# Winograd MLP weight sums: T3 formed by an accumulating GpSimd DMA, with re-signed sums and unrolled MLP chunks

A Trainium2 kernel in raw Bass, reviewed for correctness before it was run.

## The reference

~~~python
import math
import jax, jax.numpy as jnp
from jax import lax
import numpy as np
D_MODEL = 2048
BATCH = 1
SEQ = 256
DEPTH = 2
CHUNK = 64
MIX_WIDTH = D_MODEL
EPS = 1e-6
HEAD_DIM_A = 64
N_HEADS_A = (MIX_WIDTH // 2) // HEAD_DIM_A
N_KV_A = 4
GROUP_A = N_HEADS_A // N_KV_A
WINDOW = 128
WINDOW_CHUNKS = WINDOW // CHUNK
Q_BLOCK = 128
HIST = WINDOW_CHUNKS * CHUNK
KEY_SPAN = Q_BLOCK + HIST
NUM_BUCKETS = 32
MAX_DISTANCE = 128
LRU_WIDTH = MIX_WIDTH // 2
LRU_BLOCKS = 16
LRU_BLOCK_DIM = LRU_WIDTH // LRU_BLOCKS
CONV_WIDTH = 4
LRU_C = 8.0
HEAD_DIM_C = 128
N_HEADS_C = MIX_WIDTH // HEAD_DIM_C
SB_BLOCK = 128
D_FF = 4 * D_MODEL
Q_COLS = N_HEADS_A * HEAD_DIM_A
KV_COLS = N_KV_A * HEAD_DIM_A
OFF_K = Q_COLS
OFF_V = OFF_K + KV_COLS
OFF_X = OFF_V + KV_COLS
OFF_G = OFF_X + LRU_WIDTH
EVEN_IN = OFF_G + LRU_WIDTH
ODD_IN = 3 * MIX_WIDTH
N_EVEN = (DEPTH + 1) // 2
N_ODD = DEPTH // 2
kernel_name = "chunk_causal_hybrid_swa_rglru_stickbreak"
def rms_norm(x, g):
    x32 = x.astype(jnp.float32)
    y = x32 * lax.rsqrt(jnp.mean(x32 * x32, axis=-1, keepdims=True) + EPS)
    return (y * g.astype(jnp.float32)).astype(x.dtype)
def t5_bucket(rel):
    half = NUM_BUCKETS // 2
    ret = jnp.where(rel > 0, half, 0)
    n = jnp.abs(rel)
    max_exact = half // 2
    nf = jnp.maximum(n, 1).astype(jnp.float32)
    large = max_exact + (jnp.log(nf / max_exact) / math.log(MAX_DISTANCE / max_exact)
                         * (half - max_exact)).astype(jnp.int32)
    large = jnp.minimum(large, half - 1)
    return ret + jnp.where(n < max_exact, n, large)
def swa_sink_attention(q, k, v, sinks, rel_bias):
    B, S = q.shape[0], q.shape[1]
    nb = S // Q_BLOCK
    qb = q.reshape(B, nb, Q_BLOCK, N_KV_A, GROUP_A, HEAD_DIM_A)
    kidx = jnp.arange(nb)[:, None] * Q_BLOCK + jnp.arange(KEY_SPAN)[None, :]
    kp = jnp.pad(k, ((0, 0), (HIST, 0), (0, 0), (0, 0)))
    vp = jnp.pad(v, ((0, 0), (HIST, 0), (0, 0), (0, 0)))
    kb = jnp.take(kp, kidx, axis=1)
    vb = jnp.take(vp, kidx, axis=1)
    logits = jnp.einsum('bnqhgd,bnshd->bnhgqs', qb, kb,
                        preferred_element_type=jnp.float32) * (HEAD_DIM_A ** -0.5)
    qi = jnp.arange(Q_BLOCK)
    sj = jnp.arange(KEY_SPAN)
    rel = (sj[None, :] - HIST) - qi[:, None]
    bias = rel_bias[t5_bucket(rel)].astype(jnp.float32)
    bias = bias.transpose(2, 0, 1).reshape(N_KV_A, GROUP_A, Q_BLOCK, KEY_SPAN)
    q_chunk = qi // CHUNK
    k_chunk = (sj - HIST) // CHUNK
    in_window = (k_chunk[None, :] <= q_chunk[:, None]) & \
                (k_chunk[None, :] >= q_chunk[:, None] - WINDOW_CHUNKS)
    valid = in_window[None] & ((kidx - HIST) >= 0)[:, None, :]
    logits = jnp.where(valid[None, :, None, None], logits + bias, -jnp.inf)
    sink = sinks.astype(jnp.float32).reshape(N_KV_A, GROUP_A)[None, None, :, :, None, None]
    m = jnp.maximum(jnp.max(logits, axis=-1, keepdims=True), sink)
    p = jnp.exp(logits - m)
    denom = jnp.sum(p, axis=-1, keepdims=True) + jnp.exp(sink - m)
    w = (p / denom).astype(v.dtype)
    out = jnp.einsum('bnhgqs,bnshd->bnqhgd', w, vb)
    return out.reshape(B, S, N_HEADS_A * HEAD_DIM_A)
def rg_lru_branch(xb, gb, conv_w, conv_b, gate_a_w, gate_a_b, gate_x_w, gate_x_b, lru_lambda):
    B, S, C = xb.shape
    xc = lax.conv_general_dilated(xb, conv_w[:, None, :], window_strides=(1,),
                                  padding=[(CONV_WIDTH - 1, 0)],
                                  dimension_numbers=('NWC', 'WIO', 'NWC'),
                                  feature_group_count=C) + conv_b
    xh = xc.reshape(B, S, LRU_BLOCKS, LRU_BLOCK_DIM)
    r = jax.nn.sigmoid((jnp.einsum('bshi,hij->bshj', xh, gate_a_w).reshape(B, S, C)
                        + gate_a_b).astype(jnp.float32))
    i = jax.nn.sigmoid((jnp.einsum('bshi,hij->bshj', xh, gate_x_w).reshape(B, S, C)
                        + gate_x_b).astype(jnp.float32))
    log_a = -LRU_C * r * jax.nn.softplus(-lru_lambda.astype(jnp.float32))
    a = jnp.exp(log_a)
    u = jnp.sqrt(-jnp.expm1(2.0 * log_a)) * (i * xc.astype(jnp.float32))
    def combine(left, right):
        a1, b1 = left
        a2, b2 = right
        return a1 * a2, a2 * b1 + b2
    _, h = lax.associative_scan(combine, (a, u), axis=1)
    y = jax.nn.gelu(gb.astype(jnp.float32), approximate=True) * h
    return y.astype(xb.dtype)
def stick_breaking_attention(q, k, v):
    B, S, H, D = q.shape
    nb = S // SB_BLOCK
    kpos = jnp.arange(S)
    qblocks = q.reshape(B, nb, SB_BLOCK, H, D).transpose(1, 0, 3, 2, 4)
    def one_block(args):
        bi, qb = args
        z = jnp.einsum('bhqd,bshd->bhqs', qb, k,
                       preferred_element_type=jnp.float32) * (HEAD_DIM_C ** -0.5)
        qpos = bi * SB_BLOCK + jnp.arange(SB_BLOCK)
        before = kpos[None, :] < qpos[:, None]
        log_keep = jnp.where(before, jax.nn.log_sigmoid(-z), 0.0)
        stick = lax.cumsum(log_keep, axis=3, reverse=True) - log_keep
        w = jnp.where(before, jnp.exp(jax.nn.log_sigmoid(z) + stick), 0.0)
        return jnp.einsum('bhqs,bshd->bqhd', w.astype(v.dtype), v)
    out = lax.map(one_block, (jnp.arange(nb), qblocks))
    return out.transpose(1, 0, 2, 3, 4).reshape(B, S, H * D)
def even_mixer(hn, w_in, conv_w, conv_b, gate_a_w, gate_a_b, gate_x_w, gate_x_b,
               lru_lambda, sinks, w_out, rel_bias):
    B, S, _ = hn.shape
    proj = hn @ w_in
    q = proj[..., :OFF_K].reshape(B, S, N_HEADS_A, HEAD_DIM_A)
    k = proj[..., OFF_K:OFF_V].reshape(B, S, N_KV_A, HEAD_DIM_A)
    v = proj[..., OFF_V:OFF_X].reshape(B, S, N_KV_A, HEAD_DIM_A)
    xb = proj[..., OFF_X:OFF_G]
    gb = proj[..., OFF_G:]
    y_a = swa_sink_attention(q, k, v, sinks, rel_bias)
    y_b = rg_lru_branch(xb, gb, conv_w, conv_b, gate_a_w, gate_a_b, gate_x_w, gate_x_b, lru_lambda)
    return jnp.concatenate([y_a, y_b], axis=-1) @ w_out
def odd_mixer(hn, w_in, w_out):
    B, S, _ = hn.shape
    proj = (hn @ w_in).reshape(B, S, 3, N_HEADS_C, HEAD_DIM_C)
    y = stick_breaking_attention(proj[:, :, 0], proj[:, :, 1], proj[:, :, 2])
    return y @ w_out
def squared_relu_mlp(hn, w_up, w_down):
    return jnp.square(jax.nn.relu(hn @ w_up)) @ w_down
def setup_inputs(seed: int = 0) -> dict:
    key = jax.random.key(seed)
    ks = jax.random.split(key, 20)
    f = jnp.float32
    def nrm(k, shape, scale):
        return jax.random.normal(k, shape, f) * scale
    x = nrm(ks[0], (BATCH, SEQ, D_MODEL), 1.0)
    rel_bias = nrm(ks[1], (NUM_BUCKETS, N_HEADS_A), 0.5)
    norm_mix = 1.0 + nrm(ks[2], (DEPTH, D_MODEL), 0.02)
    even_w_in = nrm(ks[3], (N_EVEN, D_MODEL, EVEN_IN), D_MODEL ** -0.5)
    even_conv_w = nrm(ks[4], (N_EVEN, CONV_WIDTH, LRU_WIDTH), CONV_WIDTH ** -0.5)
    even_conv_b = nrm(ks[5], (N_EVEN, LRU_WIDTH), 0.02)
    even_gate_a_w = nrm(ks[6], (N_EVEN, LRU_BLOCKS, LRU_BLOCK_DIM, LRU_BLOCK_DIM), LRU_BLOCK_DIM ** -0.5)
    even_gate_a_b = nrm(ks[7], (N_EVEN, LRU_WIDTH), 0.02)
    even_gate_x_w = nrm(ks[8], (N_EVEN, LRU_BLOCKS, LRU_BLOCK_DIM, LRU_BLOCK_DIM), LRU_BLOCK_DIM ** -0.5)
    even_gate_x_b = nrm(ks[9], (N_EVEN, LRU_WIDTH), 0.02)
    a_c = jax.random.uniform(ks[10], (N_EVEN, LRU_WIDTH), f, 0.9, 0.999)
    a0 = a_c ** (1.0 / LRU_C)
    even_lru_lambda = jnp.log(a0) - jnp.log1p(-a0)
    even_sinks = nrm(ks[11], (N_EVEN, N_HEADS_A), 0.5)
    even_w_out = nrm(ks[12], (N_EVEN, MIX_WIDTH, D_MODEL), MIX_WIDTH ** -0.5)
    odd_w_in = nrm(ks[13], (N_ODD, D_MODEL, ODD_IN), D_MODEL ** -0.5)
    odd_w_out = nrm(ks[14], (N_ODD, MIX_WIDTH, D_MODEL), MIX_WIDTH ** -0.5)
    norm_mlp = 1.0 + nrm(ks[15], (DEPTH, D_MODEL), 0.02)
    w_up = nrm(ks[16], (DEPTH, D_MODEL, D_FF), D_MODEL ** -0.5)
    w_down = nrm(ks[17], (DEPTH, D_FF, D_MODEL), D_FF ** -0.5)
    final_norm = 1.0 + nrm(ks[18], (D_MODEL,), 0.02)
    return {"x": x, "rel_bias": rel_bias, "norm_mix": norm_mix,
            "even_w_in": even_w_in, "even_conv_w": even_conv_w, "even_conv_b": even_conv_b,
            "even_gate_a_w": even_gate_a_w, "even_gate_a_b": even_gate_a_b,
            "even_gate_x_w": even_gate_x_w, "even_gate_x_b": even_gate_x_b,
            "even_lru_lambda": even_lru_lambda, "even_sinks": even_sinks,
            "even_w_out": even_w_out, "odd_w_in": odd_w_in, "odd_w_out": odd_w_out,
            "norm_mlp": norm_mlp, "w_up": w_up, "w_down": w_down, "final_norm": final_norm}
def reference(x, rel_bias, norm_mix, even_w_in, even_conv_w, even_conv_b,
              even_gate_a_w, even_gate_a_b, even_gate_x_w, even_gate_x_b,
              even_lru_lambda, even_sinks, even_w_out, odd_w_in, odd_w_out,
              norm_mlp, w_up, w_down, final_norm):
    h = x
    for layer in range(DEPTH):
        j = layer // 2
        hn = rms_norm(h, norm_mix[layer])
        if layer % 2 == 0:
            mix = even_mixer(hn, even_w_in[j], even_conv_w[j], even_conv_b[j],
                             even_gate_a_w[j], even_gate_a_b[j], even_gate_x_w[j],
                             even_gate_x_b[j], even_lru_lambda[j], even_sinks[j],
                             even_w_out[j], rel_bias)
        else:
            mix = odd_mixer(hn, odd_w_in[j], odd_w_out[j])
        h = h + mix
        h = h + squared_relu_mlp(rms_norm(h, norm_mlp[layer]), w_up[layer], w_down[layer])
    return rms_norm(h, final_norm)
_drawn_inputs = setup_inputs
def setup_inputs(seed=0):
    import zlib
    import numpy as np
    out = dict(_drawn_inputs(seed))
    spreads = {}
    factors = {'norm_mix': 4.237,
     'even_gate_a_b': 8.0,
     'even_gate_x_b': 8.0,
     'even_sinks': 64.0,
     'final_norm': 8.167,
     'norm_mlp': 6.668}
    for name, (base, spread) in spreads.items():
        noise = np.random.default_rng([zlib.crc32(name.encode()), seed]).standard_normal(out[name].shape)
        drawn = base * np.exp(spread * noise) if base else spread * noise
        out[name] = __import__('jax').numpy.asarray(drawn.astype(out[name].dtype))
    for name, factor in factors.items():
        out[name] = (out[name] * factor).astype(out[name].dtype)
    return out
~~~

## The kernel before

This version passed the check below.

Parts that the change does not touch are left out, as marked.

~~~python
import math
from contextlib import ExitStack
from dataclasses import dataclass
import numpy as np
import concourse.bass as bass
from concourse import mybir
F32 = mybir.dt.float32
F32R = mybir.dt.float32r
BF16 = mybir.dt.bfloat16
ALU = mybir.AluOpType
ACT = mybir.ActivationFunctionType
AX_X = mybir.AxisListType.X
P = 128
EPS = 1e-6
NEG = -1e30
LRU_C = 8.0
STICK = 3 * P + 2
KT = 16
GC = 256
SUB_KT = 4
MIX = 12 * 1024 + 520
AHEAD = 3
RAW_SLOTS = 4
SPLIT_SLOTS = 4
SWA_FIRST = (13, 23, 33, 45)
SWA_BIAS, SWA_MAX, SWA_EXP, SWA_NORM, SWA_TR, SWA_TRCOPY, SWA_AV, SWA_OUT = 1, 1, (3, 4, 6), 6, 8, 8, 9, 9
LRU_CONV = ((29, 29), (33, 33), (37, 38), (42, 42))
LRU_GATES = (32, 36, 44, 50)
LRU_SIGMOID = (33, 38, 44, 51)
LRU_TANH = (34, 39, 46, 53)
LRU_SQRT = (35, 39, 46, 54)
LRU_SCAN = (36, 39, 47, 54)
LRU_OUT = (45, 51, 58, 58)
LRU_OUT_LO = 2
LRU_LAMBDA = 12
# ... lines 36 to 68 left out
def build(nc, x, rel_bias, norm_mix, even_w_in, even_conv_w, even_conv_b, even_gate_a_w, even_gate_a_b,
          even_gate_x_w, even_gate_x_b, even_lru_lambda, even_sinks, even_w_out, odd_w_in, odd_w_out,
          norm_mlp, w_up, w_down, final_norm, out):
    _, S, D = x.shape
    TB = S // P
    NF = D // P
    DFF = w_up.shape[2]
    CHUNKS = DFF // D
    NB, HA = rel_bias.shape
    LW = even_conv_w.shape[2]
    NL = LW // P
    REL = 3 * P
# ... lines 81 to 83 left out
    EVEN_IN_COLS = [2 * 512, 0, 512, 3 * 512, 4 * 512, 5 * 512, 6 * 512]
    ODD_IN_COLS = [2 * D + 512 * i for i in range(4)] + [c + 512 * i for i in range(4) for c in (D, 0)]
    Q_EVEN_IN = 0
    Q_EVEN_OUT = Q_EVEN_IN + len(EVEN_IN_COLS)
    Q_MLP0 = Q_EVEN_OUT + 4
    Q_ODD_IN = Q_MLP0 + 8 * CHUNKS
    Q_ODD_OUT = Q_ODD_IN + len(ODD_IN_COLS)
    Q_MLP1 = Q_ODD_OUT + 4
    Q_END = Q_MLP1 + 8 * CHUNKS
    ctx = ExitStack()
    with ctx:
        def sb(name, shape, dt=F32):
            return ctx.enter_context(nc.sbuf_tensor(name, shape, dt))
        def sem(name):
            return ctx.enter_context(nc.semaphore(name))
# ... lines 99 to 123 left out
        with nc.sbuf_tensor("mix", [P, MIX], F32) as mix:
# ... lines 125 to 133 left out
        psum = ctx.enter_context(nc.psum_tensor("psum", [P, 8, 512], F32))
# ... lines 135 to 175 left out
        rel_dram = nc.dram_tensor("rel_dram", [HA, REL], F32, kind="Internal").ap()
        G_MIX, G_MLP, G_FIN = (0, 16), (32, 48), 64
        C_W, C_B, C_BA, C_BX, C_LAM = 0, 4 * NL, 5 * NL, 6 * NL, 7 * NL
        LAST_NORM = 4
# ... lines 180 to 220 left out
        vdup_done = sem("vdup_done")
        swa_qk, swa_soft, swa_exp, swa_r, swa_p = sem("swa_qk"), sem("swa_soft"), sem("swa_exp"), sem("swa_r"), sem("swa_p")
        swa_tr, swa_pt, swa_av, swa_hi = sem("swa_tr"), sem("swa_pt"), sem("swa_av"), sem("swa_hi")
        swa_lg, swa_p_last = sem("swa_lg"), sem("swa_p_last")
        lru_xc, lru_gate, lru_act, lru_tanh, lru_a, lru_sqrt, lru_gx = (
            sem("lru_xc"), sem("lru_gate"), sem("lru_act"), sem("lru_tanh"), sem("lru_a"), sem("lru_sqrt"), sem("lru_gx"))
        lru_tap = sem("lru_tap")
        lru_hs, lru_gelu, lru_y, lru_yhi = sem("lru_hs"), sem("lru_gelu"), sem("lru_y"), sem("lru_yhi")
        sb_z, sb_sig, sb_left, sb_wq = sem("sb_z"), sem("sb_sig"), sem("sb_left"), sem("sb_wq")
        sb_edge = sem("sb_edge")
        sb_tr, sb_w, sb_av, sb_hi = sem("sb_tr"), sem("sb_w"), sem("sb_av"), sem("sb_hi")
        y_done, y_act = [sem("y_done0"), sem("y_done1")], sem("y_act")
        x_sums, x_sum_hi, x_sum_lo = sem("x_sums"), sem("x_sum_hi"), sem("x_sum_lo")
        hg_sums, hg_sum_hi, hg_sum_lo = sem("hg_sums"), sem("hg_sum_hi"), sem("hg_sum_lo")
        f_tr, f_hi, f_full = sem("f_tr"), sem("f_hi"), sem("f_full")
        w_copy_in, w_sums, w_sum_hi, w_sum_lo = sem("w_copy_in"), sem("w_sums"), sem("w_sum_hi"), sem("w_sum_lo")
        sum_pe, part_added = sem("sum_pe"), sem("part_added")
        def by_rows(Q):
            return isinstance(Q, int) and Q == Q_EVEN_IN
        def after_sub(Q, s, wide):
            if isinstance(s, int) and s < 0:
                return 10 * Q
            if wide:
                return 10 * Q + (s + 1 if s < 7 else 10)
            if by_rows(Q):
                return 10 * Q + s + 1
            return 10 * Q + 5 * (s // 4) + (s % 4 + 1 if s % 4 < 3 else 5)
        def after_half(Q, tb):
            return 10 * Q + 8 + 2 * tb
        def after_tile(Q, i):
            if by_rows(Q):
                return 10 * Q + 7 + max(i, 1)
            return 10 * Q + 5 * (i // 2) + 4 + i % 2
        W_EVEN_IN = 0
        W_MLP0 = W_EVEN_IN + len(EVEN_IN_COLS)
        W_ODD_IN = W_MLP0
        SQUARES_BEFORE = {Q_EVEN_IN: 8, Q_ODD_IN + 4: 24}
        A_EVEN, A_MLP0 = 0, KT
        A_ODD = A_MLP0 + KT * CHUNKS
# ... lines 260 to 265 left out
        def even_out_tiles(n):
            return even_out_count(*([("swa", g) for g in range(HA // 4)] + [("lru", m) for m in range(NL // 2)])[:n // 2])
        def rows_512(v):
            return v.rearrange("p (t a) n -> p t (a n)", a=2)
        def load_quad(eng, Q, w, row, col, wide, places=range(8)):
            for s in places:
                slot = s % RAW_SLOTS
                if not (isinstance(Q, int) and 8 * Q + s < RAW_SLOTS):
                    eng.wait_ge(lo_done, 8 * Q + s - RAW_SLOTS + 1)
                if wide or by_rows(Q):
                    src = w[bass.ds(row + s * 2 * P, 2 * P), bass.ds(col, 2 * GC)]
                    eng.dma_start(rows_512(raw[:, slot]), src.rearrange("(t p) n -> p t n", p=P)).then_inc(raw_in[slot], 16)
                    continue
                g, kq = divmod(s, 4)
                src = w[bass.ds(row + kq * SUB_KT * P, SUB_KT * P), bass.ds(col + g * GC, GC)]
                eng.dma_start(raw[:, slot], src.rearrange("(t p) n -> p t n", p=P)).then_inc(raw_in[slot], 16)
        def split_hi(act, Q, s, wide=False):
            v = s + AHEAD
            slot, rs = v % SPLIT_SLOTS, v % RAW_SLOTS
            act.wait_ge(raw_in[rs], 16 * (2 * Q + v // RAW_SLOTS + 1))
            if not (isinstance(Q, int) and 8 * Q + v < SPLIT_SLOTS):
                act.wait_ge(pe_count, after_sub(Q, v - SPLIT_SLOTS, wide))
            act.activation(w_hi[:, slot], raw[:, rs], ACT.Copy).then_inc(hi_done, 1)
        def split_lo(dve, Q, s):
            v = s + AHEAD
            slot, rs = v % SPLIT_SLOTS, v % RAW_SLOTS
            dve.wait_ge(hi_done, 8 * Q + v + 1)
            dve.tensor_tensor(w_lo[:, slot], raw[:, rs], w_hi[:, slot].bitcast(F32), ALU.subtract).then_inc(lo_done, 1)
        def pe_sub(pe, Q, s, pos, op, ready, base, first, after_wide):
            g, kq = s // 4, s % 4
# ... lines 296 to 360 left out
        def dve_total(dve, Q, W, g):
            for i in (2 * g, 2 * g + 1):
                dve.wait_ge(cross_done, 4 * W + i + 1)
                dve.tensor_tensor(total[:, i], psum[:, i, 0:S], cross[:, i], ALU.add).then_inc(bank_free, 1)
        def turn_pe(pe, nrm, n, Q):
            pe.wait_ge(bank_free, 4 * Q + 4)
# ... lines 367 to 382 left out
        def turn_dve(dve, nrm, bank, k):
            dve.wait_ge(tr_hi, KT * nrm + k + 2)
            for j in range(2):
                g = norm_cols[nrm] + k + j
                dve.scalar_tensor_tensor(hg_op[:, k + j, S:2 * S], psum[:, bank, j * S:(j + 1) * S], pcol[:, 0, g:g + 1],
                                         hg_op[:, k + j, 0:S].bitcast(F32), ALU.mult, ALU.subtract).then_inc(hg_ready, 1)
        def turn_hook(nrm, n, Q):
            first = 0 if n == 3 else 1
# ... lines 391 to 403 left out
        def residual(which, eng, Q, n, nrm, scaled=False, banks=0):
            cols = bass.ds(4 * P * n, 4 * P)
            for tb in range(TB):
                if which == "dve":
                    eng.wait_ge(pe_count, after_half(Q, tb))
                    acc = psum[:, 2 * ((n + banks) % 2) + tb]
                    if scaled:
                        eng.scalar_tensor_tensor(h[:, tb, cols], acc, rstd_tok[:, tb:tb + 1], h[:, tb, cols],
                                                 ALU.mult, ALU.add).then_inc(bank_free, 2)
                    else:
                        eng.tensor_tensor(h[:, tb, cols], h[:, tb, cols], acc, ALU.add).then_inc(bank_free, 2)
                elif nrm is not None:
                    eng.wait_ge(bank_free, 4 * Q + 2 * tb + 2)
# ... lines 417 to 497 left out
        def norm_sum(dve, n):
            dve.wait_ge(sq_done_tok, 8 * (n + 1))
            if n % 2:
                var = std[:, S:S + TB]
                dve.tensor_reduce(sq_tok[:], sq_part[:], AX_X, ALU.add).then_inc(ssq_done, 1)
                dve.wait_ge(ssq_done, n + 1)
                link("dve", dve, dve.tensor_scalar(var, sq_tok[:], 1.0 / D, EPS, ALU.mult, ALU.add))
# ... lines 505 to 513 left out
        def norm(which, eng, n):
# ... lines 515 to 522 left out
            elif which == "dve":
                eng.wait_ge(norm_pe, n // 2 + 1)
                eng.tensor_scalar(std[:], psum[:, 4, 0:S + TB], 1.0 / D, EPS, ALU.mult, ALU.add).then_inc(var_done, 1)
                eng.wait_ge(std_done, n // 2 + 1)
                eng.reciprocal(rstd_all[:], std[:]).then_inc(rstd_done, 1)
# ... lines 528 to 546 left out
        X_COLS = ((0, 256), (256, 512), (512, 1024), (1024, 1536), (1536, D))
        def start_sync(sp):
            sp.dma_start(prow[0:32, 0], norm_mix.rearrange("l (t p) -> (l t) p", p=P)).then_inc(norm_in, 16)
            for c, (a, b) in enumerate(X_COLS):
                sp.dma_start(h[:, :, a:b], x[0, :, a:b].rearrange("(b p) d -> p b d", p=P)).then_inc(x_in[c], 16)
                if c < 4:
                    load_quad(sp, 0, w_even_in, 0, EVEN_IN_COLS[0], False, (c,))
            sp.dma_start(prow[C_W:C_W + 4 * NL, 1], even_conv_w[0].rearrange("w (t p) -> (w t) p", p=P)).then_inc(lru_in, 16)
            for at_row, v in ((C_B, even_conv_b), (C_BA, even_gate_a_b), (C_BX, even_gate_x_b), (C_LAM, even_lru_lambda)):
                sp.dma_start(prow[at_row:at_row + NL, 1], v[0].rearrange("(t p) -> t p", p=P)).then_inc(lru_in, 16)
            sp.dma_start(sinks[:], even_sinks[0].partition_broadcast(P)).then_inc(sink_in, 16)
        def start_act_loads(act):
            act.dma_start(prow[32:64, 0], norm_mlp.rearrange("l (t p) -> (l t) p", p=P)).then_inc(norm_in, 16)
# ... lines 560 to 582 left out
        CONSTS = 2
        RANGES = bucket_ranges(range(P - 1, P - 1 - REL, -1))
# ... lines 585 to 600 left out
        def bias_pool(pool, g):
# ... lines 602 to 604 left out
            src = bass.AP(rel_dram.tensor, rel_dram.offset + 4 * g * REL, [[1, P], [REL, 4], [1, 2 * P]])
            pool.dma_start(bias[:, g % 2], src).then_inc(bias_in[g % 2], 16)
            pool.wait_ge(bias_in[g % 2], 16 * (g // 2 + 1))
            if g >= 2:
# ... lines 609 to 743 left out
        SHAPES = ((4, P), (2, S), (2, S))
# ... lines 745 to 758 left out
        def swa_max_dve(dve, g):
# ... lines 760 to 772 left out
            link("dve", dve, dve.tensor_scalar(smx[:, 2], smx[:, 1], -1.0, None, ALU.mult))
            dve.tensor_tensor(rows(3), rows(2), sink, ALU.add).then_inc(swa_soft, 1)
        def swa_exp_act(act, g, n):
            act.wait_ge(swa_soft, g + 1)
# ... lines 777 to 783 left out
        def swa_norm_dve(dve, g):
# ... lines 785 to 788 left out
            swa_scale(dve, 2, swa_p_last)
        def swa_scale(eng, n, signal):
            c0, c1 = ((0, 4), (4, 6), (6, 8))[n]
            p = part(lg[:, n], n)
            r = smx[:, 7, c0:c1].unsqueeze(2).to_broadcast([P, c1 - c0, SHAPES[n][1]])
            eng.tensor_tensor(p, p, r, ALU.mult).then_inc(signal, 1)
        def swa_norm_pool(pool, g):
            pool.wait_ge(bias_ready, 2 * min(g + 2, 4))
# ... lines 797 to 832 left out
        def swa_out_act(act, g):
            act.wait_ge(swa_av, g + 1)
            for half in range(2):
                src, hi, _ = swa_views(g, half)
                act.activation(hi, src, ACT.Copy).then_inc(swa_hi, 1)
        def swa_out_dve(dve, g):
            dve.wait_ge(swa_hi, 2 * (g + 1))
            for half in range(2):
                src, hi, lo = swa_views(g, half)
                dve.tensor_tensor(lo, src, hi.bitcast(F32), ALU.subtract).then_inc(ff_ready, 1)
        def lru_conv_dve(dve, m, taps):
            if taps[0] == 3:
# ... lines 845 to 903 left out
        def lru_scan_dve(dve, m):
# ... lines 905 to 909 left out
            for t in range(2):
                dve.tensor_tensor_scan(hs[:, 2 * m + t], g_a[:, t], g_s[:, t], 0.0, ALU.mult, ALU.add).then_inc(lru_hs, 1)
        def lru_out_act(act, m):
            act.wait_ge(proj_done, 4 * (5 + m // 2) + 2 * (m % 2) + 2)
# ... lines 914 to 926 left out
        def lru_lo_dve(dve, m):
            dve.wait_ge(lru_yhi, m + 1)
            gl = gl_pair[:, m % 2]
            for t in range(2):
                n = NL + 2 * m + t
                dve.tensor_tensor(ff_op[:, n, S:2 * S], gl[:, t], ff_op[:, n, 0:S].bitcast(F32),
                                  ALU.subtract).then_inc(ff_ready, 1)
        for m, k in ((2, 0), (3, 0), (4, 1), (5, 2), (6, 3), (7, 4)):
            at_key("pe", k, x_pe_pair, m)
# ... lines 936 to 1016 left out
        def stick_dve(dve, n):
# ... lines 1018 to 1020 left out
            dve.tensor_tensor_scan(left[:, n % 2, ::-1], stay[:, n % 2, ::-1], whole[:, ::-1], 0.0,
                                   ALU.mult, ALU.add).then_inc(sb_left, 1)
            dve.wait_ge(sb_sig, 2 * n + 2)
            dve.wait_ge(sb_left, n + 1)
# ... lines 1025 to 1048 left out
        def out_dve(dve, n):
            dve.wait_ge(sb_hi, n + 1)
            dve.tensor_tensor(ff_op[:, n, S:2 * S], psum[:, 7, 0:S], ff_op[:, n, 0:S].bitcast(F32),
                              ALU.subtract).then_inc(ff_ready, 1)
        ODD = 1000
        LOGITS = [8 * (5 + 2 * (j // 4)) + 5 + 4 * (j % 4) for j in range(12)] + [93, 94, 96, 97]
        WEIGHTS = [k + 4 for k in LOGITS[:12]] + [96, 97, 98, 99]
        V_SUMS = [k + 8 for k in LOGITS[:11]] + [96, 97, 98, 99, 100]
# ... lines 1057 to 1086 left out
        def both(*hooks):
# ... lines 1088 to 1090 left out
            return hook
        def run_quad(which, eng, Q, w, row, col, op, ready, base, leave, hook=None, after_wide=False):
            if which == "sp":
                load_quad(eng, Q, w, row, col, False, range(RAW_SLOTS, 8) if isinstance(Q, int) and Q == 0 else range(8))
            elif which == "pe":
                quad_pe(eng, Q, op, ready, base, after_wide, hook)
            else:
                quad_split(which, eng, Q, leave, hook)
        def run_quad_wide(which, eng, Q, w, row, col, op, ready, base, leave, nth, hook=None, after_wide=True, until=8, ahead=None):
            if which == "sp":
                load_quad(eng, Q, w, row, col, True)
# ... lines 1102 to 1108 left out
        PAIR = [(1, 0), (0, 0), (0, 2), (0, 3), (1, 1), (0, 4), (0, 5), (0, 1), (0, 6), (0, 7)] + [(1, s) for s in range(2, 8)]
        AT_T1, AT_B11, AT_B22, AT_B21 = 0, 1, 4, 7
        SUM_AFTER = {6: (0,), 8: (1, 2)}
        SUM_SPLIT = {3: 0, 4: 1, 6: 2}
        SUM_AT = (0, 1, 0)
        A0 = (A_MLP0, A_MLP1)
        T0 = (0, 4 * CHUNKS)
        def up_pair(layer, c, p):
            Q0 = (Q_MLP0, Q_MLP1)[layer]
            return Pair(Q0 + 8 * c + 2 * p, T0[layer] + 4 * c + p, CHUNKS * layer + c, 2 * CHUNKS * layer + 2 * c + p, w_up[layer],
                        0, D * c + 1024 * p, KT * (2 * layer + 1), p, True, isinstance(c, int) and c + p == 0)
        def down_pair(layer, c, p):
            Q0 = (Q_MLP0, Q_MLP1)[layer]
            return Pair(Q0 + 8 * c + 4 + 2 * p, T0[layer] + 4 * c + 2 + p, CHUNKS * layer + c, None, w_down[layer],
# ... lines 1123 to 1129 left out
        def load_pair(sp, d):
            Q, T = d.Q, d.T
            for v, (n, s) in enumerate(PAIR):
                slot = v % RAW_SLOTS
                sp.wait_ge(lo_done, 8 * Q + (AT_B22 + 1 if v == AT_B22 + RAW_SLOTS else v - RAW_SLOTS) + 1)
                src = d.w[bass.ds(d.row + s * 2 * P, 2 * P), bass.ds(d.col + n * 2 * GC, 2 * GC)].rearrange("(t p) n -> p t n", p=P)
                sp.dma_start(rows_512(raw[:, slot]), src).then_inc(raw_in[slot], 16)
                if v == AT_B11:
                    src = d.w[bass.ds(d.row, 2 * P), bass.ds(d.col + 2 * GC, 2 * GC)].rearrange("(t p) n -> p t n", p=P)
                    if T:
                        sp.wait_ge(w_sum_lo, 3 * T - 1)
                    sp.dma_start(w_sum[:, 1], src).then_inc(w_copy_in, 16)
        def sums_of_x(dve, first, second, signal, count):
            a11, a21 = first[:, :, 0:P], first[:, :, P:S]
            a12, a22 = second[:, :, 0:P], second[:, :, P:S]
            s1, s2, s3, s4 = (x_sum[:, i].rearrange("p (t n) -> p t n", t=2) for i in range(4))
            dve.tensor_tensor(s1, a21, a22, ALU.add).then_inc(signal, 1)
            dve.tensor_tensor(s3, a11, a21, ALU.subtract).then_inc(signal, 1)
            dve.wait_ge(signal, count + 1)
            dve.tensor_tensor(s2, s1, a11, ALU.subtract).then_inc(signal, 1)
            dve.wait_ge(signal, count + 3)
            dve.tensor_tensor(s4, a12, s2, ALU.subtract).then_inc(signal, 1)
        def hg_sums_dve(dve, layer, nrm):
            dve.wait_ge(hg_ready, KT * nrm + 4)
            dve.tensor_tensor(x_full, hg_op[:, 0:4, 0:S].bitcast(F32), hg_op[:, 0:4, S:2 * S].bitcast(F32), ALU.add).then_inc(hg_sums, 1)
            dve.wait_ge(hg_sums, 5 * layer + 1)
            sums_of_x(dve, x_full[:, 0:2], x_full[:, 2:4], hg_sums, 5 * layer + 1)
        def hg_sums_split(which, eng, layer):
            if which == "act":
                eng.wait_ge(hg_sums, 5 * layer + 5)
                eng.activation(hg_sum_op[:, :, 0], x_sum, ACT.Copy).then_inc(hg_sum_hi, 1)
            else:
                eng.wait_ge(hg_sum_hi, layer + 1)
                eng.tensor_tensor(hg_sum_op[:, :, 1], x_sum, hg_sum_op[:, :, 0].bitcast(F32), ALU.subtract).then_inc(hg_sum_lo, 1)
        def ff_sums_dve(dve, C):
            dve.wait_ge(f_full, 2 * C + 2)
            sums_of_x(dve, total[:, 0:2], total[:, 2:4], x_sums, 4 * C)
        def ff_sums_split(which, eng, d):
            if which == "act":
                eng.wait_ge(x_sums, 4 * d.C + 4)
                eng.wait_ge(sum_pe, 3 * d.T)
                eng.activation(ff_sum_op[:, :, 0], x_sum, ACT.Copy).then_inc(x_sum_hi, 1)
            else:
                eng.wait_ge(x_sum_hi, d.C + 1)
                eng.tensor_tensor(ff_sum_op[:, :, 1], x_sum, ff_sum_op[:, :, 0].bitcast(F32), ALU.subtract).then_inc(x_sum_lo, 1)
        def w_sum_t1(dve, Q):
            dve.wait_ge(raw_in[0], 16 * (2 * Q + 1))
            dve.wait_ge(raw_in[1], 16 * (2 * Q + 1))
            dve.tensor_tensor(w_sum[:, 0], rows_512(raw[:, 0]), rows_512(raw[:, 1]), ALU.subtract).then_inc(w_sums, 1)
        def w_sum_t2_t3(dve, Q, T):
            dve.wait_ge(raw_in[0], 16 * (2 * Q + 2))
            dve.wait_ge(w_sums, 4 * T + 1)
            dve.tensor_tensor(w_sum[:, 0], rows_512(raw[:, 0]), w_sum[:, 0], ALU.subtract).then_inc(w_sums, 1)
            dve.wait_ge(w_copy_in, 16 * (T + 1))
            dve.tensor_tensor(w_sum[:, 1], rows_512(raw[:, 0]), w_sum[:, 1], ALU.subtract).then_inc(w_sums, 1)
        def w_sum_t4(dve, Q, T):
            dve.wait_ge(raw_in[3], 16 * (2 * Q + 2))
            dve.wait_ge(w_sums, 4 * T + 2)
            dve.tensor_tensor(w_sum[:, 0], rows_512(raw[:, 3]), w_sum[:, 0], ALU.subtract).then_inc(w_sums, 1)
        def w_sum_split(which, eng, T, j):
            src = w_sum[:, SUM_AT[j]]
            if which == "act":
                eng.wait_ge(w_sums, 4 * T + 2 + j)
                if not (isinstance(T, int) and T == 0):
                    eng.wait_ge(sum_pe, 3 * T + j - 2)
                eng.activation(w_sum_op[:, j, 0], src, ACT.Copy).then_inc(w_sum_hi, 1)
            else:
                eng.wait_ge(w_sum_hi, 3 * T + j + 1)
                eng.tensor_tensor(w_sum_op[:, j, 1], src, w_sum_op[:, j, 0].bitcast(F32), ALU.subtract).then_inc(w_sum_lo, 1)
        def pair_split(which, eng, d, v):
            Q, T = d.Q, d.T
            slot = v % SPLIT_SLOTS
            src = w_sum[:, 0] if v == AT_T1 else rows_512(raw[:, slot])
            if which == "act":
                if v == AT_T1:
                    eng.wait_ge(w_sums, 4 * T + 1)
                else:
                    eng.wait_ge(raw_in[slot], 16 * (2 * Q + v // RAW_SLOTS + 1))
                if v >= SPLIT_SLOTS:
                    eng.wait_ge(pe_count, after_pair(Q, v - SPLIT_SLOTS))
                elif d.after_wide:
                    eng.wait_ge(pe_count, after_sub(Q - 1, 8 + v - SPLIT_SLOTS, True))
                else:
                    eng.wait_ge(pe_count, after_pair(Q - 2, 16 + v - SPLIT_SLOTS))
                eng.activation(rows_512(w_hi[:, slot]), src, ACT.Copy).then_inc(hi_done, 1)
            else:
                if v == AT_T1:
                    w_sum_t1(eng, Q)
                eng.wait_ge(hi_done, 8 * Q + v + 1)
                eng.tensor_tensor(rows_512(w_lo[:, slot]), src, rows_512(w_hi[:, slot]).bitcast(F32),
                                  ALU.subtract).then_inc(lo_done, 1)
        def split_after_pair(d):
            def ahead(which, eng, v):
                if which == "act":
                    eng.wait_ge(raw_in[v], 16 * (2 * d.Q + 5))
                    eng.wait_ge(pe_count, after_pair(d.Q, 12 + v))
                    eng.activation(w_hi[:, v], raw[:, v], ACT.Copy).then_inc(hi_done, 1)
                else:
                    eng.wait_ge(hi_done, 8 * d.Q + 17 + v)
                    eng.tensor_tensor(w_lo[:, v], raw[:, v], w_hi[:, v].bitcast(F32), ALU.subtract).then_inc(lo_done, 1)
            return ahead
        def pair_ahead(d):
            return lambda which, eng, v: pair_split(which, eng, d, v)
        def pair_add(dve, tb, n, bank, signal, count):
            cols = slice(4 * P * n, 4 * P * (n + 1))
            dve.scalar_tensor_tensor(h[:, tb, cols], psum[:, bank], rstd_tok[:, tb:tb + 1], h[:, tb, cols],
                                     ALU.mult, ALU.add).then_inc(signal, count)
        def z_of(d, n):
            return z_second[d.p] if n else z_first
# ... lines 1239 to 1258 left out
        def f_split(which, eng, d, layer, c, n, full=False):
            for b in range(2):
                src = psum[:, 4 + 2 * n + b].rearrange("p (t n) -> p t n", t=2)
                k = 8 * d.p + 4 * n + 2 * b
                if which == "act":
                    eng.wait_ge(f_tr, 4 * d.U + 2 * n + b + 1)
                    eng.activation(ff_op[:, k:k + 2, 0:S], src, ACT.Copy).then_inc(f_hi, 1)
                    if full:
                        eng.activation(total[:, 2 * b:2 * b + 2], src, ACT.Copy).then_inc(f_full, 1)
                else:
                    eng.wait_ge(f_hi, 4 * d.U + 2 * n + b + 1)
                    if full:
                        eng.wait_ge(f_full, 2 * d.C + b + 1)
                    eng.tensor_tensor(ff_op[:, k:k + 2, S:2 * S], src, ff_op[:, k:k + 2, 0:S].bitcast(F32),
                                      ALU.subtract).then_inc(ff_ready, 2)
        def second_hook(d, layer, c, turn_at, split_at):
            def hook(which, eng, s):
# ... lines 1276 to 1293 left out
        def pair_dve(dve, d, ahead, hook):
            Q, T = d.Q, d.T
            A, B, C, D = pair_banks(d.p)
            n0, n1 = 2 * d.p, 2 * d.p + 1
            for s in range(16):
                if s == 4:
                    w_sum_t4(dve, Q, T)
                if s < 16 - AHEAD:
                    pair_split("dve", dve, d, s + AHEAD)
                else:
                    ahead("dve", dve, s + AHEAD - 16)
                if s == 1:
                    if not d.up:
                        dve.wait_ge(pe_count, after_pair(Q, AT_T1))
                        pair_add(dve, 1, n1, B, part_added, 1)
                    w_sum_t2_t3(dve, Q, T)
                if s == 2 and not d.up:
                    dve.wait_ge(pe_count, after_pair(Q, AT_B11))
                    pair_add(dve, 0, n0, A, part_added, 1)
                if s == 5 and not d.up:
                    dve.wait_ge(sum_pe, 3 * T + 1)
                    pair_add(dve, 0, n1, A, part_added, 1)
                if s in SUM_SPLIT:
                    w_sum_split("dve", dve, T, SUM_SPLIT[s])
                if s == 7 and not d.up:
                    dve.wait_ge(sum_pe, 3 * T + 2)
                    pair_add(dve, 1, n0, A, part_added, 1)
                if s == 10:
                    dve.wait_ge(part_added, 4 * T + 4)
                    for tb, bank in enumerate((C, D)):
                        dve.wait_ge(pe_count, after_pair_half(Q, 0, tb))
                        if d.up:
                            dve.tensor_tensor(z_first[:, tb], psum[:, bank], z_first[:, tb], ALU.add).then_inc(bank_free, 2)
                        else:
                            pair_add(dve, tb, n0, bank, bank_free, 2)
                if hook:
                    hook("dve", dve, s)
            for tb, bank in enumerate((B, A)):
                dve.wait_ge(pe_count, after_pair_half(Q, 1, tb))
                if d.up:
                    z = z_second[d.p]
                    dve.tensor_tensor(z[:, tb], psum[:, bank], z[:, tb], ALU.add).then_inc(bank_free, 2)
                else:
                    pair_add(dve, tb, n1, bank, bank_free, 2)
        def part_copy(act, d, n, tb, bank):
            act.activation(z_of(d, n)[:, tb], psum[:, bank], ACT.Copy).then_inc(part_added, 1)
        def pair_act(act, d, ahead, hook, sums):
            Q, T = d.Q, d.T
            A, B, C, D = pair_banks(d.p)
# ... lines 1343 to 1368 left out
        def pair_pe(pe, d, hook):
            Q, T = d.Q, d.T
            A, B, C, D = pair_banks(d.p)
# ... lines 1372 to 1434 left out
                if which == "pe" and s == pe_at:
                    turn_pe(eng, nrm, n, d.Q + n % 2)
                if which in ("act", "dve") and s == at:
                    for pair in range(2):
                        (turn_act if which == "act" else turn_dve)(eng, nrm, 4 + 2 * (n % 2) + pair, 4 * n + 2 * pair)
            return hook
        def run_pair(which, eng, d, ahead, hook=None, sums=False):
            if which == "sp":
                load_pair(eng, d)
            elif which == "pe":
                pair_pe(eng, d, hook)
            elif which == "act":
                pair_act(eng, d, ahead, hook, sums)
            else:
                pair_dve(eng, d, ahead, hook)
        def last_square_hook(nrm, Q):
            def hook(which, eng, s):
                if which == "act" and s == 0:
                    for tb in range(TB):
                        eng.wait_ge(bank_free, 4 * Q + 2 * tb + 2)
                        square_act(eng, nrm, 3, tb)
            return hook
        def mixer_in(which, eng, w, Q0, cols, leave_of, nrm, key0, wide):
            for n, col in enumerate(cols):
                hook = stage_hook(Q0, key0, Q0 + n)
                if n == 0:
                    hook = both(norm_hook(nrm), hook)
                if n == 0 and nrm:
                    hook = both(last_square_hook(nrm, Q0 - 1), turn_hook(nrm, 3, Q0 - 1), hook)
                if n < wide:
                    run_quad_wide(which, eng, Q0 + n, w, 0, col, hg_op, hg_ready, KT * nrm, leave_of(Q0 + n), n, hook)
# ... lines 1466 to 1484 left out
        def mlp(which, eng, layer, Q0, A0, nrm):
            wd = w_down[layer]
            last_layer = nrm + 1 == LAST_NORM
            def down(c, n, prep, hook, until=8):
                Q = Q0 + 8 * c + 4 + n
# ... lines 1490 to 1499 left out
            def ff_split_hook(d):
# ... lines 1501 to 1503 left out
                return hook
            def chunk(c):
                up0, up1 = up_pair(layer, c, 0), up_pair(layer, c, 1)
                down0, down1 = down_pair(layer, c, 0), down_pair(layer, c, 1)
# ... lines 1508 to 1514 left out
                if not (isinstance(c, int) and c == CHUNKS - 1):
                    run_pair(which, eng, down0, pair_ahead(down1), second)
                    run_pair(which, eng, down1, pair_ahead(up_pair(layer, c + 1, 0)))
                    return
                nxt = nrm + 1
                if last_layer:
                    run_pair(which, eng, down0, split_after_pair(down0), both(second, square_hook(down0, nxt, 0, 12)))
                    down(c, 2, nxt, both(square_hook(down0, nxt, 1, 1), end_hook))
                    down(c, 3, nxt, end_hook, 8 - AHEAD)
                    return
                run_pair(which, eng, down0, pair_ahead(down1),
                         both(second, square_hook(down0, nxt, 0, 12), pair_turn_hook(down0, nxt, 0, 12, 13)))
                run_pair(which, eng, down1, split_after_pair(down1),
                         both(square_hook(down0, nxt, 1, 1), pair_turn_hook(down0, nxt, 1, 3, 4),
                              square_hook(down1, nxt, 2, 12), pair_turn_hook(down1, nxt, 2, 12, 13)))
            chunk(0)
            if which == "sp":
                for c in range(1, CHUNKS - 1):
                    chunk(c)
            else:
                with eng.Fori(1, CHUNKS - 1) as c:
                    chunk(c)
            chunk(CHUNKS - 1)
        def program(which, eng):
            mixer_in(which, eng, w_even_in, Q_EVEN_IN, EVEN_IN_COLS, even_in_leave, 0, 0, 0)
            mixer_out(which, eng, w_even_out, Q_EVEN_OUT, A_EVEN, 1, Q_EVEN_IN, 0, 0)
            mlp(which, eng, 0, Q_MLP0, A_MLP0, 1)
            mixer_in(which, eng, w_odd_in, Q_ODD_IN, ODD_IN_COLS, odd_in_leave, 2, ODD, 4)
            mixer_out(which, eng, w_odd_out, Q_ODD_OUT, A_ODD, 3, Q_ODD_IN, ODD, 1)
            mlp(which, eng, 1, Q_MLP1, A_MLP1, 3)
        Q_LAST = Q_END - 4
        LAST_COLS = slice(3 * 512, D)
        def end_hook(which, eng, s):
            if which == "act" and s == 0:
                eng.preload_act_table(ACT.Sqrt)
        def gain_pool(pool):
            pool.wait_ge(ff_ready, A_MLP1 + KT * CHUNKS)
            pool.dma_start(g_fin, final_norm.partition_broadcast(P)).then_inc(g_in, 16)
            pool.wait_ge(g_in, 16)
# ... lines 1554 to 1557 left out
        def end_leave(which, eng):
            for tb in range(TB):
# ... lines 1560 to 1571 left out
                eng.scalar_tensor_tensor(h[:, tb, LAST_COLS], psum[:, tb], r, h[:, tb, LAST_COLS],
                                         ALU.mult, ALU.add).then_inc(bank_free, 2)
                eng.wait_ge(sq_done_tok, 8 * LAST_NORM + 7 + tb)
                eng.tensor_scalar(v, sq_part[:, tb, 3:4], 1.0 / D, sq_tok[:, tb:tb + 1], ALU.mult, ALU.add).then_inc(var_done, 1)
                eng.wait_ge(std_done, LAST_NORM // 2 + tb + 1)
                eng.reciprocal(r, v).then_inc(rstd_done, 1)
# ... lines 1578 to 1591 left out
        def end_act(act):
# ... lines 1593 to 1597 left out
            act.dma_start(out[0, P:S, 512:1024], y_tok[:, 1, 512:1024]).then_inc(out_done, 16)
        def end_sync(sp):
            for n, (a, b) in enumerate(((0, 1024), (1024, D))):
                sp.wait_ge(y_done[0], n + 1)
                sp.dma_start(out[0, 0:P, a:b], y_tok[:, 0, a:b]).then_inc(out_done, 16)
            for at, signal, n in ((1024, y_done[1], 1), (0, y_act, 1), (1536, y_done[1], 2)):
                sp.wait_ge(signal, n)
                sp.dma_start(out[0, P:S, at:at + 512], y_tok[:, 1, at:at + 512]).then_inc(out_done, 16)
            sp.wait_ge(out_done, 16 * 6)
        block = ctx.enter_context(nc.Block())
        @block.sync
        def _(sp):
            start_sync(sp)
            program("sp", sp)
            end_sync(sp)
        @block.gpsimd
        def _(pool):
            start_pool(pool)
            for g in range(2):
                bias_pool(pool, g)
            for g in range(4):
                swa_norm_pool(pool, g)
                if g < 2:
                    bias_pool(pool, g + 2)
                if g in (1, 2):
                    for m in (2 * g - 2, 2 * g - 1):
                        lru_in_pool(pool, m)
            stick_const_pool(pool)
            for n in range(NF):
                stick_pool(pool, n)
            gain_pool(pool)
        @block.scalar
        def _(act):
            start_act_loads(act)
            start_act(act)
            program("act", act)
            end_act(act)
        @block.vector
        def _(dve):
            start_dve(dve)
            program("dve", dve)
            end_dve(dve)
        @block.tensor
        def _(pe):
            start_pe(pe)
            program("pe", pe)
_INS = ["x", "rel_bias", "norm_mix", "even_w_in", "even_conv_w", "even_conv_b", "even_gate_a_w", "even_gate_a_b",
        "even_gate_x_w", "even_gate_x_b", "even_lru_lambda", "even_sinks", "even_w_out", "odd_w_in", "odd_w_out",
        "norm_mlp", "w_up", "w_down", "final_norm"]
def kernel(**inputs):
# ... lines 1648 to 1653 left out
    for name in _INS:
        a = _np.ascontiguousarray(inputs[name])
        arrays[f"in_{name}_dram"] = a
        args[name] = nc.dram_tensor(f"in_{name}_dram", a.shape, _mybir.dt.from_np(a.dtype), kind="ExternalInput").ap()
    shape = inputs["x"].shape
    out = nc.dram_tensor("out_0_dram", shape, _mybir.dt.float32, kind="ExternalOutput").ap()
# ... lines 1660 to 1663 left out
~~~

## The change

The Winograd step in each MLP pair is rewritten in a variant whose third weight sum is a plain addition, T3 = B12 + B22. SP still copies B12 into `w_sum[:, 1]`, and an accumulating DMA from the GpSimd queue now adds B22. This takes one [128, 1024] subtraction per pair off the Vector engine. The activation sums and T2 change sign to match, `w_sums` drops to three increments per pair, and the MLP chunks are unrolled on every engine.

~~~diff
--- before.py
+++ after.py
@@ -232,8 +232,9 @@
         y_done, y_act = [sem("y_done0"), sem("y_done1")], sem("y_act")
         x_sums, x_sum_hi, x_sum_lo = sem("x_sums"), sem("x_sum_hi"), sem("x_sum_lo")
         hg_sums, hg_sum_hi, hg_sum_lo = sem("hg_sums"), sem("hg_sum_hi"), sem("hg_sum_lo")
         f_tr, f_hi, f_full = sem("f_tr"), sem("f_hi"), sem("f_full")
+        w_added = sem("w_added")
         w_copy_in, w_sums, w_sum_hi, w_sum_lo = sem("w_copy_in"), sem("w_sums"), sem("w_sum_hi"), sem("w_sum_lo")
         sum_pe, part_added = sem("sum_pe"), sem("part_added")
         def by_rows(Q):
             return isinstance(Q, int) and Q == Q_EVEN_IN
@@ -1142,12 +1143,12 @@
         def sums_of_x(dve, first, second, signal, count):
             a11, a21 = first[:, :, 0:P], first[:, :, P:S]
             a12, a22 = second[:, :, 0:P], second[:, :, P:S]
             s1, s2, s3, s4 = (x_sum[:, i].rearrange("p (t n) -> p t n", t=2) for i in range(4))
-            dve.tensor_tensor(s1, a21, a22, ALU.add).then_inc(signal, 1)
-            dve.tensor_tensor(s3, a11, a21, ALU.subtract).then_inc(signal, 1)
+            dve.tensor_tensor(s1, a21, a22, ALU.subtract).then_inc(signal, 1)
+            dve.tensor_tensor(s3, a21, a11, ALU.subtract).then_inc(signal, 1)
             dve.wait_ge(signal, count + 1)
-            dve.tensor_tensor(s2, s1, a11, ALU.subtract).then_inc(signal, 1)
+            dve.tensor_tensor(s2, a11, s1, ALU.subtract).then_inc(signal, 1)
             dve.wait_ge(signal, count + 3)
             dve.tensor_tensor(s4, a12, s2, ALU.subtract).then_inc(signal, 1)
         def hg_sums_dve(dve, layer, nrm):
             dve.wait_ge(hg_ready, KT * nrm + 4)
@@ -1175,22 +1176,23 @@
         def w_sum_t1(dve, Q):
             dve.wait_ge(raw_in[0], 16 * (2 * Q + 1))
             dve.wait_ge(raw_in[1], 16 * (2 * Q + 1))
             dve.tensor_tensor(w_sum[:, 0], rows_512(raw[:, 0]), rows_512(raw[:, 1]), ALU.subtract).then_inc(w_sums, 1)
-        def w_sum_t2_t3(dve, Q, T):
+        def w_sum_t2(dve, Q, T):
             dve.wait_ge(raw_in[0], 16 * (2 * Q + 2))
-            dve.wait_ge(w_sums, 4 * T + 1)
-            dve.tensor_tensor(w_sum[:, 0], rows_512(raw[:, 0]), w_sum[:, 0], ALU.subtract).then_inc(w_sums, 1)
-            dve.wait_ge(w_copy_in, 16 * (T + 1))
-            dve.tensor_tensor(w_sum[:, 1], rows_512(raw[:, 0]), w_sum[:, 1], ALU.subtract).then_inc(w_sums, 1)
+            dve.wait_ge(w_sums, 3 * T + 1)
+            dve.tensor_tensor(w_sum[:, 0], rows_512(raw[:, 0]), w_sum[:, 0], ALU.add).then_inc(w_sums, 1)
         def w_sum_t4(dve, Q, T):
             dve.wait_ge(raw_in[3], 16 * (2 * Q + 2))
-            dve.wait_ge(w_sums, 4 * T + 2)
+            dve.wait_ge(w_sums, 3 * T + 2)
             dve.tensor_tensor(w_sum[:, 0], rows_512(raw[:, 3]), w_sum[:, 0], ALU.subtract).then_inc(w_sums, 1)
         def w_sum_split(which, eng, T, j):
             src = w_sum[:, SUM_AT[j]]
             if which == "act":
-                eng.wait_ge(w_sums, 4 * T + 2 + j)
+                if j == 1:
+                    eng.wait_ge(w_added, 16 * (T + 1))
+                else:
+                    eng.wait_ge(w_sums, 3 * T + (2 if j == 0 else 3))
                 if not (isinstance(T, int) and T == 0):
                     eng.wait_ge(sum_pe, 3 * T + j - 2)
                 eng.activation(w_sum_op[:, j, 0], src, ACT.Copy).then_inc(w_sum_hi, 1)
             else:
@@ -1201,9 +1203,9 @@
             slot = v % SPLIT_SLOTS
             src = w_sum[:, 0] if v == AT_T1 else rows_512(raw[:, slot])
             if which == "act":
                 if v == AT_T1:
-                    eng.wait_ge(w_sums, 4 * T + 1)
+                    eng.wait_ge(w_sums, 3 * T + 1)
                 else:
                     eng.wait_ge(raw_in[slot], 16 * (2 * Q + v // RAW_SLOTS + 1))
                 if v >= SPLIT_SLOTS:
                     eng.wait_ge(pe_count, after_pair(Q, v - SPLIT_SLOTS))
@@ -1305,9 +1307,9 @@
                 if s == 1:
                     if not d.up:
                         dve.wait_ge(pe_count, after_pair(Q, AT_T1))
                         pair_add(dve, 1, n1, B, part_added, 1)
-                    w_sum_t2_t3(dve, Q, T)
+                    w_sum_t2(dve, Q, T)
                 if s == 2 and not d.up:
                     dve.wait_ge(pe_count, after_pair(Q, AT_B11))
                     pair_add(dve, 0, n0, A, part_added, 1)
                 if s == 5 and not d.up:
@@ -1446,8 +1448,17 @@
             elif which == "act":
                 pair_act(eng, d, ahead, hook, sums)
             else:
                 pair_dve(eng, d, ahead, hook)
+        def w_add_pool(pool, d):
+            src = d.w[bass.ds(d.row + 2 * P, 2 * P), bass.ds(d.col + 2 * GC, 2 * GC)].rearrange("(t p) n -> p t n", p=P)
+            pool.wait_ge(w_copy_in, 16 * (d.T + 1))
+            pool.dma_start(w_sum[:, 1], src, accum_op=ALU.add).then_inc(w_added, 16)
+        def w_adds_pool(pool, layer):
+            for c in range(CHUNKS):
+                for d in (up_pair(layer, c, 0), up_pair(layer, c, 1), down_pair(layer, c, 0), down_pair(layer, c, 1)):
+                    if layer == 0 or c < CHUNKS - 1 or d.up or d.p == 0:
+                        w_add_pool(pool, d)
         def last_square_hook(nrm, Q):
             def hook(which, eng, s):
                 if which == "act" and s == 0:
                     for tb in range(TB):
@@ -1526,16 +1537,10 @@
                          both(second, square_hook(down0, nxt, 0, 12), pair_turn_hook(down0, nxt, 0, 12, 13)))
                 run_pair(which, eng, down1, split_after_pair(down1),
                          both(square_hook(down0, nxt, 1, 1), pair_turn_hook(down0, nxt, 1, 3, 4),
                               square_hook(down1, nxt, 2, 12), pair_turn_hook(down1, nxt, 2, 12, 13)))
-            chunk(0)
-            if which == "sp":
-                for c in range(1, CHUNKS - 1):
-                    chunk(c)
-            else:
-                with eng.Fori(1, CHUNKS - 1) as c:
-                    chunk(c)
-            chunk(CHUNKS - 1)
+            for c in range(CHUNKS):
+                chunk(c)
         def program(which, eng):
             mixer_in(which, eng, w_even_in, Q_EVEN_IN, EVEN_IN_COLS, even_in_leave, 0, 0, 0)
             mixer_out(which, eng, w_even_out, Q_EVEN_OUT, A_EVEN, 1, Q_EVEN_IN, 0, 0)
             mlp(which, eng, 0, Q_MLP0, A_MLP0, 1)
@@ -1622,10 +1627,12 @@
                 if g in (1, 2):
                     for m in (2 * g - 2, 2 * g - 1):
                         lru_in_pool(pool, m)
             stick_const_pool(pool)
+            w_adds_pool(pool, 0)
             for n in range(NF):
                 stick_pool(pool, n)
+            w_adds_pool(pool, 1)
             gain_pool(pool)
         @block.scalar
         def _(act):
             start_act_loads(act)
~~~

## The check

The check is the build for the chip, then a run in the instruction-level simulator with its race detector on. The run must end, and the outputs must be finite and agree with the reference within bounds. The ways it can end:

A. it passes
B. a data race: two accesses to the same memory (SBUF, PSUM or DRAM) that nothing orders, a PSUM bank conflict among them
C. a semaphore race: a wait that different increments can meet, or an increment or clear that is not ordered with a wait and can change what the wait sees
D. deadlock or hang: instructions wait on each other for ever, whether the build finds the cycle, the simulator stops, or the run times out
E. NaN or inf turns up in an output or on the way
F. wrong values: finite, but they differ from the reference by more than the check allows
G. a read of memory that was never written or still holds another tile's data, or an access out of bounds
H. the build refuses the kernel: no space, an operand or instruction that the hardware rules do not allow, or a check of the builder such as low-precision accumulation
I. the chip stops the program with an error

## The review, before the run

**Algebra.** This carries the most risk for values.
- The new sums are S1 = A21−A22, S2 = A11−S1, S3 = A21−A11 and S4 = A12−S2. The weight sums are T1 = B12−B11, T2 = B22+T1, T3 = B12+B22 and T4 = B21−T2.
- U2 = A11·B11 + S2·T2 = (A11−A21)(B12+B22) + A21·B11 + A22(B22+B12−B11).
- Adding S3·T3 leaves U3 = A21·B11 + A22(B22+B12−B11).
- U3 + A22·T4 = A21·B11 + A22·B21, which is C21.
- U3 + S1·T1 = A21·B12 + A22·B22, which is C22.
- U2 + S1·T1 + S4·B22 = A11·B12 + A12·B22, which is C12.
- Every product is added, as in the old form, where T4 was already `raw[3] - w_sum[:, 0]`. The `pair_add` sequence (P5, P1, U2, U3) therefore stays valid.

**Address of B22.** `PAIR[4]` is (1, 1), so it starts at row `d.row + 2*P` and column `d.col + 2*GC`. `w_add_pool` uses the same slice and the same `(t p) n -> p t n` layout as the SP copy. Both sides are fp32, so there is no cast.

**`w_sum[:, 1]`.**
- SP writes B12 after `sp.wait_ge(w_sum_lo, 3 * T - 1)`, which is the previous pair's j = 1 low split.
- Pool waits for `w_copy_in` ≥ 16(T+1) before it issues the accumulate. The Trainium skill's DMA page requires this for a read-modify-write, and requires GpSimd as the issuer.
- ACT waits for `w_added` ≥ 16(T+1). DVE waits for `w_sum_hi` ≥ 3T+2, which follows ACT's read. The next SP copy follows DVE's read.
- One copy and one accumulate are in flight at a time, so neither shared DMA semaphore can be met by a later transfer.

**`w_sums` counts.**
- T1, T2 and T4 give 3T+1, 3T+2 and 3T+3. The waits are 3T+1 (T1 split, `w_sum_t2`), 3T+2 (j = 0, `w_sum_t4`) and 3T+3 (j = 2).
- Layer 1 starts at T = 16 with 48 increments already made. No visible wait keeps the factor of four; the remaining `4 *` counts belong to `x_sums` and other semaphores.

**`w_sum[:, 0]` and `raw`.**
- T4 overwrites T2 at s = 4, after DVE's j = 0 split at s = 3 has waited for ACT's read.
- T2 reads `raw[0]` after the v = 4 low split. SP's v = 8 load still waits for the v = 5 low split, which follows T2 on DVE.
- `w_sum_t4` still precedes the v = 7 low split.

**Pool trips.**
- CHUNKS = 4. Layer 0 issues T = 0..15. Layer 1 issues T = 16..30, leaving out the last `down1`, because the last layer runs `down(c, 2)` and `down(c, 3)` unpaired. Each `run_pair` has exactly one accumulate, in the same order.

**Deadlock.**
- The chain SP copy T, Pool add T, ACT/DVE j = 1, SP copy T+1 has no cycle. SP issues the copy at v = 1, before any load that needs this pair's later splits.
- The odd mixer follows MLP0, so holding `stick_pool` behind T = 15 does not block MLP0. `gain_pool` after T = 30 first waits for `ff_ready`, which does not depend on `g_fin`.

**Activation sums.** There are still four increments. S2 waits for S1 (`count + 1`) and S4 waits for S2 (`count + 3`). The 5·layer base for `hg_sums` still holds.

**Unrolling.** The visible `isinstance` tests that chunks 1 and 2 reach compare against exact values (`c + p == 0`, `c == CHUNKS - 1`, `T == 0`), so integer c = 1 and 2 take the former loop's path. SP was already unrolled.

**Numerics.** The combinations have similar size and are still split into high and low parts. For the non-negative squared ReLU, A21−A22 is no larger in magnitude than A21+A22.

**Least trusted place.** `w_adds_pool(pool, 0)` stands behind `stick_const_pool(pool)`, whose body is not shown. If that function waited for MLP0 to release memory, Pool would never add T = 0 and ACT would stop at `w_added`. The split between a constant part and a per-head loop suggests constants that can be built early. A smaller doubt is whether the builder accepts this `accum_op` transfer. It is a GpSimd fp32 DRAM-to-SBUF transfer with 512-element rows, which breaks no stated rule.

Chances: A 0.77, B 0.04, C 0.02, D 0.08, E 0.01, F 0.03, G 0.01, H 0.03, I 0.01.

Forecast: A

## The result

The version passed the check. It also gave the right result on a Trainium2 chip.

## Which parts matter

Each of these was run through the same check:

- the change without its part at lines 1192 to 1192 (from `eng.wait_ge(w_sums, 4 * T + 2 + j)`) of the kernel before: failed with a data race ("RaceCondition: Single-core race (core 0) / READ(w_sum) without proper synchronization with prior op WRITE(w_sum) that updates w_added to 16, but this READ only waited on w_added >= 0. The prior op is SDMA packets on SWDGE queue 0 (qPoolDynamic) engines 0,1,2,3,4,5,6,7,8,9,10,11,12,13,14,15 (#9 on engine 0). / Prior Instruction I-1701 :  PL DMACopy wait:S[w_copy_in]>=16 out=[dt.float32@w_sum_set+1024:[[2048, 128], [512, 2], [1, 512]]] in=[dt.float32@in_w_up_dram_set+2097664:[[8192, 128], [1048576, 2], [1, 512]]] queue=qPoolDynamic mode=Copy oob_is_err=Tru")

## Why

**The products still add up.** The new activation sums are S1 = A21−A22, S2 = A11−S1, S3 = A21−A11 and S4 = A12−S2. The weight sums are T1 = B12−B11, T2 = B22+T1, T3 = B12+B22 and T4 = B21−T2. With U2 = A11·B11 + S2·T2 and U3 = U2 + S3·T3, the identities close:

- U3 + A22·T4 = C21
- U3 + S1·T1 = C22
- U2 + S1·T1 + S4·B22 = C12

The signs changed only together. Leaving `s3` as `a11, a21` would flip the sign of S3·T3 and spoil the second block row of the product (not run).

**The accumulate reads the right block.** `w_add_pool` takes rows from `d.row + 2 * P` and columns from `d.col + 2 * GC`, which is `PAIR[4]`, (1, 1). The tool message confirms it for the first pair. Its source offset is 2097664 with a row step of 8192, and 256·8192 + 512 = 2097664. Its output is `w_sum_set+1024`, the second 1024-element slot.

**Copy before accumulate.** `pool.wait_ge(w_copy_in, 16 * (d.T + 1))` holds the accumulate until SP's copy of B12 has landed. The Trainium skill, "DMA: Bandwidth & Descriptors", says that an accumulating DMA reads its destination and writes it later, with nothing holding the bytes in between. Without this wait the copy and the accumulate could be in flight together (not run).

**Accumulate before read.** This is the place the evidence decides. In the new version `eng.wait_ge(w_added, 16 * (T + 1))` guards the j = 1 split. The run with the old line `eng.wait_ge(w_sums, 4 * T + 2 + j)` put back failed with a data race: "this READ only waited on w_added >= 0".

The counts explain it. At T = 0 and j = 1 the old line asks for `w_sums` ≥ 3. DVE meets that with T1, T2 and T4, all of them writes to `w_sum[:, 0]`. None of the three says anything about Pool's DMA into `w_sum[:, 1]`. In the kernel before, the third increment was T3 itself, so the same number carried the right meaning.

**Read before the next copy.** SP waits for `sp.wait_ge(w_sum_lo, 3 * T - 1)`. That count is 3(T−1)+2, the previous pair's j = 1 low split, which itself follows ACT's read. So at most one transfer feeds `w_copy_in` and one feeds `w_added` at a time.

**Counts.** `w_sums` rises by three per pair, and its waits are 3T+1, 3T+2 and 3T+3. By count, a leftover `4 * T + 2 + j` for j = 2 would ask for 4 at T = 0. Only the next pair's T1 supplies that, and DVE reaches it after its own j = 2 split, so it would wait for ever. The run with the old line stopped at the race and does not show this.

**Pool trips.** Layer 0 issues T = 0..15 and layer 1 T = 16..30. The filter drops the last `down1`, which the last layer never runs as a pair. One accumulate too many would wait for a copy that never comes (not run).

**Pool order.** `w_adds_pool(pool, 0)` stands after `stick_const_pool(pool)` and before the `stick_pool` loop. The full run ended, so nothing ahead of it waits for a step of MLP0 that needs the first accumulate.

**Not settled.** Only one part was left out in a run. No run isolates the `w_copy_in` wait, the sign changes or the trip filter, and no run shows whether the unrolling was needed for correctness.

## On a chip

The version also gave the right result on a Trainium2 chip, so the simulator's pass is backed by a chip run. What stays open is other timings of the DMA engines. By the same DMA page another DMA's write to the same bytes that lands between the accumulate's read and its write is lost, and by the code the `w_copy_in`, `w_added` and `w_sum_lo` waits leave no such write.

## The review in hindsight

The forecast of A was right. The deciding step was the walk round `w_sum[:, 1]`: SP copy, Pool accumulate, ACT read, DVE read, next SP copy, each with its wait and count. The run with the old wait put back confirms that the ACT link in that chain is necessary, since it raced against exactly the DMA that `w_added` guards.

The algebra was worked out in full instead of being taken from the diff, and it closes. The recount of `w_sums` from four to three per pair, layer 1's base of 48 included, also holds.

The largest doubt was that Pool might be held up in `stick_const_pool(pool)`, whose body is left out above. The run ended, so that doubt is closed by the result; the visible lines could not close it. The smaller doubt, whether the builder takes the `accum_op` transfer, is closed in the same way. `gain_pool` also waits for `g_in`, which its own DMA raises.

## What to carry to other kernels

When one step of a computation moves from an engine to a DMA, every reader of its result must be ordered behind the DMA's completion, which the full count of the DMA's own semaphore shows; here ACT is ordered by its own wait and DVE through a step that had that wait. An old count on the engine's semaphore may still be reached, by increments that now mean something else, as the run with the old wait showed. Recount every wait on a semaphore whose increments per trip have changed. For an accumulating DMA, also check the wait before it, because by the Trainium skill's DMA page nothing protects its destination between its read and its write.
